# A change to a kernel

A Trainium2 kernel in Tile. Each change is traced through the code before it is run; then its result is given, and at the end why.

## The reference

~~~python
import numpy as np
def setup_inputs():
    batch, seq_len, hidden_dim = 8, 1024, 1024
    intermediate_dim = 4 * hidden_dim
    return {
        "x": np.random.randn(batch, seq_len, hidden_dim).astype(np.float32),
        "w_gate": np.random.randn(hidden_dim, intermediate_dim).astype(np.float32),
        "w_up": np.random.randn(hidden_dim, intermediate_dim).astype(np.float32),
        "w_down": np.random.randn(intermediate_dim, hidden_dim).astype(np.float32),
    }
def reference(x: np.ndarray, w_gate: np.ndarray, w_up: np.ndarray, w_down: np.ndarray) -> np.ndarray:
    gate = x @ w_gate
    up = x @ w_up
    gate = 0.5 * gate * (1 + np.tanh(np.sqrt(2 / np.pi) * (gate + 0.044715 * gate ** 3)))
    h = gate * up
    return (h @ w_down).astype(np.float32)
import numpy as _np_drawn
_drawn = setup_inputs
def setup_inputs():
    _np_drawn.random.seed(177362081)
    return _drawn()
~~~

## The kernel

This version passes the check below.

~~~python
from contextlib import ExitStack
import concourse.bass as bass
import concourse.tile as tile
from concourse import bass_utils, mybir
from concourse._compat import with_exitstack
from concourse.masks import make_identity
FP32 = mybir.dt.float32
BF16 = mybir.dt.bfloat16
@with_exitstack
def kernel_body(
    ctx: ExitStack,
    tc: tile.TileContext,
    x: bass.AP,
    w_gate: bass.AP,
    w_up: bass.AP,
    w_down: bass.AP,
    out: bass.AP,
):
    nc = tc.nc
    x2 = x.flatten_outer_dims()
    out2 = out.flatten_outer_dims()
    M, K = x2.shape
    _, I = w_gate.shape
    H = w_down.shape[1]
    P = 128
    KC = K // P
    IC = I // P
    MT = 512
    NB = 256
    HT = 512
    n_mt = M // MT
    n_nb = I // NB
    n_ns = NB // P
    n_hh = H // HT
    n_m128 = MT // P
    wg_v = w_gate.rearrange("(kc k) n -> k kc n", k=P)
    wu_v = w_up.rearrange("(kc k) n -> k kc n", k=P)
    wd_v = w_down.rearrange("(nc n) h -> n nc h", n=P)
    wg_bf = nc.dram_tensor("geglu_wg_bf", (P, KC, I), BF16, kind="Internal").ap()
    wu_bf = nc.dram_tensor("geglu_wu_bf", (P, KC, I), BF16, kind="Internal").ap()
    const_pool = ctx.enter_context(tc.tile_pool(name="const", bufs=1))
    identity = const_pool.tile([P, P], BF16)
    make_identity(nc, identity)
    wd_pool = ctx.enter_context(tc.tile_pool(name="wd", bufs=1))
    wds_pool = ctx.enter_context(tc.tile_pool(name="wdstage", bufs=1))
    xT_pool = ctx.enter_context(tc.tile_pool(name="xT", bufs=2))
    xld_pool = ctx.enter_context(tc.tile_pool(name="xld", bufs=5))
    xbf_pool = ctx.enter_context(tc.tile_pool(name="xbf", bufs=5))
    wstage_pool = ctx.enter_context(tc.tile_pool(name="wstage", bufs=2))
    wbf_pool = ctx.enter_context(tc.tile_pool(name="wbf", bufs=2))
    hT_pool = ctx.enter_context(tc.tile_pool(name="hT", bufs=1))
    tmp_pool = ctx.enter_context(tc.tile_pool(name="tmp", bufs=4))
    out_pool = ctx.enter_context(tc.tile_pool(name="outsb", bufs=4))
    psum_pool = ctx.enter_context(tc.tile_pool(name="psum", bufs=2, space=bass.MemoryType.PSUM))
    tpsum_pool = ctx.enter_context(tc.tile_pool(name="tpsum", bufs=2, space=bass.MemoryType.PSUM))
    wd_b = wd_pool.tile([P, IC, H], BF16)
    WDC = 4
    for c in range(IC // WDC):
        wd_f = wds_pool.tile([P, WDC, H], FP32, tag="wdf")
        nc.sync.dma_start(out=wd_f, in_=wd_v[:, c * WDC:(c + 1) * WDC, :])
        nc.any.tensor_copy(out=wd_b[:, c * WDC:(c + 1) * WDC, :], in_=wd_f)
    for mi in range(n_mt):
        m0 = mi * MT
        xT_sb = xT_pool.tile([P, KC, MT], BF16, tag="xT")
        xbs = []
        for mm in range(MT // P):
            x_tile = xld_pool.tile([P, K], FP32, tag="xld")
            nc.sync.dma_start(out=x_tile, in_=x2[m0 + mm * P:m0 + (mm + 1) * P, :])
            xb_tile = xbf_pool.tile([P, K], BF16, tag="xbf")
            nc.any.tensor_copy(out=xb_tile, in_=x_tile)
            xbs.append(xb_tile)
        for kc in range(KC):
            tp = tpsum_pool.tile([P, MT], BF16, tag="tps")
            for mm in range(MT // P):
                nc.tensor.transpose(
                    tp[:, mm * P:(mm + 1) * P],
                    xbs[mm][:, kc * P:(kc + 1) * P],
                    identity,
                )
            nc.any.tensor_copy(out=xT_sb[:, kc, :], in_=tp)
        hT_sb = hT_pool.tile([P, IC, MT], BF16, tag="hTsb")
        for nb in range(n_nb):
            nsl = slice(nb * NB, (nb + 1) * NB)
            if mi == 0:
                wg_f = wstage_pool.tile([P, KC, NB], FP32, tag="wsf")
                nc.sync.dma_start(out=wg_f, in_=wg_v[:, :, nsl])
                wg_b = wbf_pool.tile([P, KC, NB], BF16, tag="wgb")
                nc.any.tensor_copy(out=wg_b, in_=wg_f)
                nc.sync.dma_start(out=wg_bf[:, :, nsl], in_=wg_b)
                wu_f = wstage_pool.tile([P, KC, NB], FP32, tag="wsf")
                nc.sync.dma_start(out=wu_f, in_=wu_v[:, :, nsl])
                wu_b = wbf_pool.tile([P, KC, NB], BF16, tag="wub")
                nc.any.tensor_copy(out=wu_b, in_=wu_f)
                nc.sync.dma_start(out=wu_bf[:, :, nsl], in_=wu_b)
            else:
                wg_b = wbf_pool.tile([P, KC, NB], BF16, tag="wgb")
                nc.sync.dma_start(out=wg_b, in_=wg_bf[:, :, nsl])
                wu_b = wbf_pool.tile([P, KC, NB], BF16, tag="wub")
                nc.sync.dma_start(out=wu_b, in_=wu_bf[:, :, nsl])
            for ns in range(n_ns):
                ncidx = nb * n_ns + ns
                pg = psum_pool.tile([P, MT], FP32, tag="pg")
                pu = psum_pool.tile([P, MT], FP32, tag="pu")
                for kc in range(KC):
                    nc.tensor.matmul(
                        pg,
                        wg_b[:, kc, ns * P:(ns + 1) * P],
                        xT_sb[:, kc, :],
                        start=(kc == 0),
                        stop=(kc == KC - 1),
                    )
                for kc in range(KC):
                    nc.tensor.matmul(
                        pu,
                        wu_b[:, kc, ns * P:(ns + 1) * P],
                        xT_sb[:, kc, :],
                        start=(kc == 0),
                        stop=(kc == KC - 1),
                    )
                gl = tmp_pool.tile([P, MT], BF16, tag="gl")
                nc.scalar.activation(
                    gl, pg, mybir.ActivationFunctionType.Gelu_apprx_tanh
                )
                nc.vector.tensor_tensor(
                    hT_sb[:, ncidx, :], gl, pu, mybir.AluOpType.mult
                )
        for m128 in range(n_m128):
            for hh in range(n_hh):
                po = psum_pool.tile([P, HT], FP32, tag="po")
                for ncidx in range(IC):
                    nc.tensor.matmul(
                        po,
                        hT_sb[:, ncidx, m128 * P:(m128 + 1) * P],
                        wd_b[:, ncidx, hh * HT:(hh + 1) * HT],
                        start=(ncidx == 0),
                        stop=(ncidx == IC - 1),
                    )
                ot = out_pool.tile([P, HT], FP32, tag="ot")
                nc.any.tensor_copy(out=ot, in_=po)
                mm0 = m0 + m128 * P
                nc.sync.dma_start(
                    out=out2[mm0:mm0 + P, hh * HT:(hh + 1) * HT], in_=ot
                )
_INS = ['x', 'w_gate', 'w_up', 'w_down']
_OUTS = [((8, 1024, 1024), 'float32')]
def kernel(**inputs):
    import numpy as _np
    import concourse.bacc as _bacc
    import concourse.tile as _tile
    from concourse import mybir as _mybir
    from concourse.bass_utils import run_bass_kernel_spmd as _run
    nc = _bacc.Bacc("TRN2", target_bir_lowering=False, num_devices=1)
    arrays, args = {}, []
    for name in _INS:
        a = _np.ascontiguousarray(inputs[name])
        if a.dtype.kind in "iu":
            a = a.astype(_np.int64)
        arrays[f"in_{name}_dram"] = a
        args.append(nc.dram_tensor(f"in_{name}_dram", a.shape, _mybir.dt.from_np(a.dtype), kind="ExternalInput").ap())
    for i, (shape, dtype) in enumerate(_OUTS):
        dt = _mybir.dt.from_np(_np.dtype(dtype))
        args.append(nc.dram_tensor(f"out_{i}_dram", shape, dt, kind="ExternalOutput").ap())
    with _tile.TileContext(nc) as tc:
        kernel_body(tc, *args)
    r = _run(nc, [arrays], core_ids=[0])
    got = tuple(r.results[0][f"out_{i}_dram"] for i in range(len(_OUTS)))
    return got[0]
~~~

## The check

Each version is built for the chip and then run in the instruction-level simulator with its race detector on. The run must end, and the outputs must be finite and agree with the reference within bounds. A version can fail by a data race, a semaphore race, a deadlock, NaN or inf, wrong values, a read of memory that it has not written, or a refusal by the build. The simulator fills memory that was never written with NaN and refuses most reads of bytes that still belong to an earlier tile. Tile gives a tile its slot at its first write; tiles of one tag take their slots in the order in which the code first writes them, while other ready work may be reordered; a deadlock over slots is found when the kernel is built.

## Change 1, to the kernel above

~~~diff
--- before.py
+++ after.py
@@ -3,9 +3,15 @@
 import concourse.tile as tile
 from concourse import bass_utils, mybir
 from concourse._compat import with_exitstack
-from concourse.masks import make_identity
 FP32 = mybir.dt.float32
-BF16 = mybir.dt.bfloat16
+FP16 = mybir.dt.float16
+ADD = mybir.AluOpType.add
+SUB = mybir.AluOpType.subtract
+MUL = mybir.AluOpType.mult
+GELU = mybir.ActivationFunctionType.Gelu_apprx_tanh
+COPY = mybir.ActivationFunctionType.Copy
+HSC = 1.0 / 16.0
+OSC = 16.0
 @with_exitstack
 def kernel_body(
     ctx: ExitStack,
@@ -19,128 +25,339 @@
     nc = tc.nc
     x2 = x.flatten_outer_dims()
     out2 = out.flatten_outer_dims()
+    P = 128
     M, K = x2.shape
-    _, I = w_gate.shape
+    I = w_gate.shape[1]
     H = w_down.shape[1]
-    P = 128
-    KC = K // P
-    IC = I // P
-    MT = 512
-    NB = 256
-    HT = 512
-    n_mt = M // MT
-    n_nb = I // NB
-    n_ns = NB // P
-    n_hh = H // HT
-    n_m128 = MT // P
-    wg_v = w_gate.rearrange("(kc k) n -> k kc n", k=P)
-    wu_v = w_up.rearrange("(kc k) n -> k kc n", k=P)
+    TOK = 1024
+    MH = 512
+    HH = H // 2
+    KH = K // P // 2
+    NPASS = M // TOK
+    NP = I // P // 2
+    G = MH // P
+    WSRC = 3
+    w_v = [w.rearrange("(kc k) n -> k kc n", k=P) for w in (w_gate, w_up)]
     wd_v = w_down.rearrange("(nc n) h -> n nc h", n=P)
-    wg_bf = nc.dram_tensor("geglu_wg_bf", (P, KC, I), BF16, kind="Internal").ap()
-    wu_bf = nc.dram_tensor("geglu_wu_bf", (P, KC, I), BF16, kind="Internal").ap()
-    const_pool = ctx.enter_context(tc.tile_pool(name="const", bufs=1))
-    identity = const_pool.tile([P, P], BF16)
-    make_identity(nc, identity)
-    wd_pool = ctx.enter_context(tc.tile_pool(name="wd", bufs=1))
-    wds_pool = ctx.enter_context(tc.tile_pool(name="wdstage", bufs=1))
-    xT_pool = ctx.enter_context(tc.tile_pool(name="xT", bufs=2))
-    xld_pool = ctx.enter_context(tc.tile_pool(name="xld", bufs=5))
-    xbf_pool = ctx.enter_context(tc.tile_pool(name="xbf", bufs=5))
-    wstage_pool = ctx.enter_context(tc.tile_pool(name="wstage", bufs=2))
-    wbf_pool = ctx.enter_context(tc.tile_pool(name="wbf", bufs=2))
-    hT_pool = ctx.enter_context(tc.tile_pool(name="hT", bufs=1))
-    tmp_pool = ctx.enter_context(tc.tile_pool(name="tmp", bufs=4))
-    out_pool = ctx.enter_context(tc.tile_pool(name="outsb", bufs=4))
-    psum_pool = ctx.enter_context(tc.tile_pool(name="psum", bufs=2, space=bass.MemoryType.PSUM))
-    tpsum_pool = ctx.enter_context(tc.tile_pool(name="tpsum", bufs=2, space=bass.MemoryType.PSUM))
-    wd_b = wd_pool.tile([P, IC, H], BF16)
-    WDC = 4
-    for c in range(IC // WDC):
-        wd_f = wds_pool.tile([P, WDC, H], FP32, tag="wdf")
-        nc.sync.dma_start(out=wd_f, in_=wd_v[:, c * WDC:(c + 1) * WDC, :])
-        nc.any.tensor_copy(out=wd_b[:, c * WDC:(c + 1) * WDC, :], in_=wd_f)
-    for mi in range(n_mt):
-        m0 = mi * MT
-        xT_sb = xT_pool.tile([P, KC, MT], BF16, tag="xT")
-        xbs = []
-        for mm in range(MT // P):
-            x_tile = xld_pool.tile([P, K], FP32, tag="xld")
-            nc.sync.dma_start(out=x_tile, in_=x2[m0 + mm * P:m0 + (mm + 1) * P, :])
-            xb_tile = xbf_pool.tile([P, K], BF16, tag="xbf")
-            nc.any.tensor_copy(out=xb_tile, in_=x_tile)
-            xbs.append(xb_tile)
-        for kc in range(KC):
-            tp = tpsum_pool.tile([P, MT], BF16, tag="tps")
-            for mm in range(MT // P):
-                nc.tensor.transpose(
-                    tp[:, mm * P:(mm + 1) * P],
-                    xbs[mm][:, kc * P:(kc + 1) * P],
-                    identity,
+    xh = nc.dram_tensor("x_half", (M, K), FP16, kind="Internal").ap()
+    wop = [
+        nc.dram_tensor(f"w_ops{i}", (NP, P, 4096), FP16, kind="Internal").ap()
+        for i in range(2)
+    ]
+    wdop = nc.dram_tensor("wd_ops", (14, P, 8, HH), FP16, kind="Internal").ap()
+    const = ctx.enter_context(tc.tile_pool(name="const", bufs=1))
+    ring = ctx.enter_context(tc.tile_pool(name="ring", bufs=6))
+    tmp = ctx.enter_context(tc.tile_pool(name="tmp", bufs=14))
+    psum = ctx.enter_context(
+        tc.tile_pool(name="psum", bufs=8, space=bass.MemoryType.PSUM)
+    )
+    xq = {
+        n: const.tile([P, KH, MH], FP16, name=f"x_{n}")
+        for n in ("b11", "b12", "b21", "b22", "t1", "t2", "t3", "t4")
+    }
+    hq = {
+        n: const.tile([P, NP, MH], FP16, name=f"h_{n}")
+        for n in ("a11", "a12", "a21", "a22", "s3")
+    }
+    ctx.enter_context(tc.manual_schedule())
+    def cast_x(p):
+        r = slice(p * TOK, (p + 1) * TOK)
+        nc.gpsimd.dma_start(out=xh[r, :], in_=x2[r, :])
+    def transpose_x(p):
+        for n, kh, mh in (("b11", 0, 0), ("b21", 1, 0), ("b12", 0, 1), ("b22", 1, 1)):
+            r0 = p * TOK + mh * MH
+            nc.sync.dma_start_transpose(
+                out=xq[n], in_=xh[r0 : r0 + MH, kh * MH : (kh + 1) * MH]
+            )
+    def sums_x():
+        t = nc.vector.tensor_tensor
+        t(xq["t1"], xq["b12"], xq["b11"], SUB)
+        t(xq["t2"], xq["b22"], xq["t1"], SUB)
+        t(xq["t3"], xq["b22"], xq["b12"], SUB)
+        t(xq["t4"], xq["b21"], xq["t2"], SUB)
+    chunks = {}
+    def raw(c):
+        return c[:, 0:2048].rearrange("p (k n) -> p k n", n=2 * P)
+    def ssum(c):
+        return c[:, 2048:4096].rearrange("p (s k n) -> p s k n", s=4, k=KH)
+    def load_w(p, i):
+        if i >= NP:
+            p, i = p + 1, i - NP
+        if p >= NPASS:
+            return
+        for w in range(2):
+            c = ring.tile([P, 4096], FP16, tag="ring", name="wc")
+            chunks[p, i, w] = c
+            if from_source(p, i):
+                nc.gpsimd.dma_start(
+                    out=raw(c), in_=w_v[w][:, :, i * 2 * P : (i + 1) * 2 * P]
                 )
-            nc.any.tensor_copy(out=xT_sb[:, kc, :], in_=tp)
-        hT_sb = hT_pool.tile([P, IC, MT], BF16, tag="hTsb")
-        for nb in range(n_nb):
-            nsl = slice(nb * NB, (nb + 1) * NB)
-            if mi == 0:
-                wg_f = wstage_pool.tile([P, KC, NB], FP32, tag="wsf")
-                nc.sync.dma_start(out=wg_f, in_=wg_v[:, :, nsl])
-                wg_b = wbf_pool.tile([P, KC, NB], BF16, tag="wgb")
-                nc.any.tensor_copy(out=wg_b, in_=wg_f)
-                nc.sync.dma_start(out=wg_bf[:, :, nsl], in_=wg_b)
-                wu_f = wstage_pool.tile([P, KC, NB], FP32, tag="wsf")
-                nc.sync.dma_start(out=wu_f, in_=wu_v[:, :, nsl])
-                wu_b = wbf_pool.tile([P, KC, NB], BF16, tag="wub")
-                nc.any.tensor_copy(out=wu_b, in_=wu_f)
-                nc.sync.dma_start(out=wu_bf[:, :, nsl], in_=wu_b)
             else:
-                wg_b = wbf_pool.tile([P, KC, NB], BF16, tag="wgb")
-                nc.sync.dma_start(out=wg_b, in_=wg_bf[:, :, nsl])
-                wu_b = wbf_pool.tile([P, KC, NB], BF16, tag="wub")
-                nc.sync.dma_start(out=wu_b, in_=wu_bf[:, :, nsl])
-            for ns in range(n_ns):
-                ncidx = nb * n_ns + ns
-                pg = psum_pool.tile([P, MT], FP32, tag="pg")
-                pu = psum_pool.tile([P, MT], FP32, tag="pu")
-                for kc in range(KC):
-                    nc.tensor.matmul(
-                        pg,
-                        wg_b[:, kc, ns * P:(ns + 1) * P],
-                        xT_sb[:, kc, :],
-                        start=(kc == 0),
-                        stop=(kc == KC - 1),
-                    )
-                for kc in range(KC):
-                    nc.tensor.matmul(
-                        pu,
-                        wu_b[:, kc, ns * P:(ns + 1) * P],
-                        xT_sb[:, kc, :],
-                        start=(kc == 0),
-                        stop=(kc == KC - 1),
-                    )
-                gl = tmp_pool.tile([P, MT], BF16, tag="gl")
-                nc.scalar.activation(
-                    gl, pg, mybir.ActivationFunctionType.Gelu_apprx_tanh
+                nc.sync.dma_start(out=c, in_=wop[w][i])
+    def from_source(p, i):
+        return p < 2 or (p == 2 and i < NP // 2)
+    def keeps(p, i):
+        return (p == 1 and i >= NP // 2) or (p == 2 and i < NP // 2)
+    def sums_w(p, i, w):
+        if i >= NP:
+            p, i = p + 1, i - NP
+        if p >= NPASS or not from_source(p, i):
+            return
+        c = chunks[p, i, w]
+        r, s = raw(c), ssum(c)
+        a11, a12 = r[:, 0:KH, 0:P], r[:, KH : 2 * KH, 0:P]
+        a21, a22 = r[:, 0:KH, P : 2 * P], r[:, KH : 2 * KH, P : 2 * P]
+        t = nc.vector.tensor_tensor
+        t(s[:, 0], a21, a22, ADD)
+        t(s[:, 1], s[:, 0], a11, SUB)
+        t(s[:, 2], a11, a21, SUB)
+        t(s[:, 3], a12, s[:, 1], SUB)
+        if keeps(p, i):
+            nc.sync.dma_start(out=wop[w][i], in_=c)
+    def wd_load(q):
+        st = hq["s3"].rearrange("p a b -> p (a b)")[:, 0:4096]
+        nc.gpsimd.dma_start(
+            out=st.rearrange("p (t h) -> p t h", t=4), in_=wd_v[:, 4 * q : 4 * q + 4, :]
+        )
+    def wd_views():
+        f = hq["s3"].rearrange("p a b -> p (a b)")
+        st = f[:, 0:4096].rearrange("p (j e h) -> p j e h", j=2, e=2)
+        tt = f[:, 4096:8192].rearrange("p (v j h) -> p v j h", v=4, j=2)
+        b11, b12 = st[:, :, 0, 0:HH], st[:, :, 0, HH : 2 * HH]
+        b21, b22 = st[:, :, 1, 0:HH], st[:, :, 1, HH : 2 * HH]
+        return tt, b11, b12, b21, b22
+    def wd_sums(k):
+        tt, b11, b12, b21, b22 = wd_views()
+        t = nc.vector.tensor_tensor
+        if k == 0:
+            t(tt[:, 1], b12, b11, SUB)
+        elif k == 1:
+            t(tt[:, 0], b22, tt[:, 1], SUB)
+        elif k == 2:
+            t(tt[:, 2], b22, b12, SUB)
+        else:
+            t(tt[:, 3], b21, tt[:, 0], SUB)
+    def wd_store(q):
+        tt, b11, b12, b21, b22 = wd_views()
+        nb, o = q // 4, 2 * (q % 4)
+        def dst(v):
+            return wdop[2 * v + nb, :, o : o + 2, :]
+        for v, src in (
+            (0, b11), (1, b21), (5, b22),
+            (2, tt[:, 0]), (3, tt[:, 1]), (4, tt[:, 2]), (6, tt[:, 3]),
+        ):
+            nc.sync.dma_start(out=dst(v), in_=src)
+    dchunks = {}
+    def load_d(p, k):
+        if k >= 14:
+            return
+        c = ring.tile([P, 8, HH], FP16, tag="ring", name="dc")
+        dchunks[p, k] = c
+        nc.sync.dma_start(out=c, in_=wdop[k])
+    SEQ = [
+        ("P1", 0), ("P1", 1), ("P5", 0), ("P6", 0), ("P6", 1), ("P5", 1), ("P7", 0),
+        ("P7", 1), ("P2", 0), ("P4", 0), ("P4", 1), ("P2", 1), ("P3", 0), ("P3", 1),
+    ]
+    def w_operand(c, name):
+        r, s = raw(c), ssum(c)
+        return {
+            "P1": lambda k: r[:, k, 0:P],
+            "P2": lambda k: r[:, KH + k, 0:P],
+            "P4": lambda k: r[:, KH + k, P : 2 * P],
+            "P5": lambda k: s[:, 0, k],
+            "P6": lambda k: s[:, 1, k],
+            "P7": lambda k: s[:, 2, k],
+            "P3": lambda k: s[:, 3, k],
+        }[name]
+    X_OPERAND = {
+        "P1": "b11", "P2": "b21", "P3": "b22", "P4": "t4", "P5": "t1", "P6": "t2", "P7": "t3",
+    }
+    pending = []
+    def pair(p, i, extra):
+        bank = {}
+        t = {}
+        def tl(n):
+            t[n] = tmp.tile([P, MH], FP32, tag="tmp", name="t")
+            return t[n]
+        def product(name, w):
+            b = {"P1": "a", "P6": "a", "P7": "a", "P4": "a", "P5": "b", "P3": "b", "P2": "c"}[name]
+            first = name in ("P1", "P5", "P2")
+            if first:
+                bank[b, w] = psum.tile([P, MH], FP32, tag="ps", name=f"ps_{b}{w}")
+            ps = bank[b, w]
+            lhs = w_operand(chunks[p, i, w], name)
+            rhs = xq[X_OPERAND[name]]
+            for k in range(KH):
+                nc.tensor.matmul(
+                    ps, lhs(k), rhs[:, k, :],
+                    start=(first and k == 0), stop=(k == KH - 1),
+                    skip_group_check=True,
                 )
-                nc.vector.tensor_tensor(
-                    hT_sb[:, ncidx, :], gl, pu, mybir.AluOpType.mult
-                )
-        for m128 in range(n_m128):
-            for hh in range(n_hh):
-                po = psum_pool.tile([P, HT], FP32, tag="po")
-                for ncidx in range(IC):
-                    nc.tensor.matmul(
-                        po,
-                        hT_sb[:, ncidx, m128 * P:(m128 + 1) * P],
-                        wd_b[:, ncidx, hh * HT:(hh + 1) * HT],
-                        start=(ncidx == 0),
-                        stop=(ncidx == IC - 1),
-                    )
-                ot = out_pool.tile([P, HT], FP32, tag="ot")
-                nc.any.tensor_copy(out=ot, in_=po)
-                mm0 = m0 + m128 * P
-                nc.sync.dma_start(
-                    out=out2[mm0:mm0 + P, hh * HT:(hh + 1) * HT], in_=ot
-                )
+        def snap(n, w):
+            nc.scalar.activation(tl((n, w)), bank["a", w], COPY, scale=1.0 if w == 0 else HSC)
+        def add(n, b, w):
+            o = t[n, w]
+            if w == 0:
+                nc.vector.tensor_tensor(o, bank[b, w], o, ADD)
+            else:
+                nc.vector.scalar_tensor_tensor(o, bank[b, w], HSC, o, MUL, ADD)
+        def gelu(n):
+            nc.scalar.activation(t[n, 0], t[n, 0], GELU)
+        def prod(n, h):
+            nc.gpsimd.tensor_tensor(hq[h][:, i, :], t[n, 1], t[n, 0], MUL)
+        def h21():
+            nc.vector.scalar_tensor_tensor(
+                hq["a12"][:, i, :], bank["a", 1], HSC, t["gl21"], MUL, MUL
+            )
+        def gelu21():
+            nc.scalar.activation(tl("gl21"), bank["a", 0], GELU)
+        after = {
+            1: [lambda: snap("s1", 0)],
+            2: [lambda: snap("s1", 1)],
+            4: [lambda: snap("s2", 0)],
+            5: [lambda: snap("s2", 1)],
+            7: [lambda: snap("s3", 0)],
+            8: [lambda: snap("s3", 1), lambda: add("s3", "b", 0)],
+            9: [lambda: gelu("s3"), lambda: add("s3", "b", 1), lambda: add("s1", "c", 0)],
+            10: [gelu21, lambda: prod("s3", "a22"), lambda: gelu("s1")],
+            11: [h21],
+            12: [lambda: add("s1", "c", 1)],
+            13: [lambda: prod("s1", "a11"), lambda: add("s2", "b", 0)],
+            14: [lambda: add("s2", "b", 1)],
+        }
+        for k, (name, w) in enumerate(SEQ, 1):
+            product(name, w)
+            if k == 1:
+                for f in pending:
+                    f()
+                pending.clear()
+            for f in after.get(k, ()):
+                f()
+            for f in extra.get(k, ()):
+                f()
+        pending.extend([lambda: gelu("s2"), lambda: prod("s2", "a21")])
+    def gate_up(p):
+        for i in range(NP):
+            extra = {k: [] for k in range(1, 15)}
+            extra[1].append(lambda i=i: load_w(p, i + 2) if i + 2 < NP else None)
+            if i + 1 < NP:
+                extra[3].append(lambda i=i: sums_w(p, i + 1, 0))
+                extra[5].append(lambda i=i: sums_w(p, i + 1, 1))
+            if p == 0:
+                for q in range(8):
+                    s0 = 21 * q + 2
+                    for ds, f in (
+                        (0, lambda q=q: wd_load(q)),
+                        (14, lambda: wd_sums(0)),
+                        (15, lambda: wd_sums(1)),
+                        (16, lambda: wd_sums(2)),
+                        (17, lambda: wd_sums(3)),
+                        (17, lambda q=q: wd_store(q)),
+                    ):
+                        at, k = divmod(s0 + ds - 1, 14)
+                        if at == i:
+                            extra[k + 1].append(f)
+            if i == 4 and p + 1 < NPASS:
+                extra[2].append(lambda: cast_x(p + 1))
+            if i >= NP - 2:
+                extra[10].append(lambda i=i: load_d(p, 2 * (i - NP + 2)))
+                extra[12].append(lambda i=i: load_d(p, 2 * (i - NP + 2) + 1))
+            pair(p, i, extra)
+    DSEQ = ["P1", "P2", "P6", "P5", "P7", "P3", "P4"]
+    D_OPERAND = {
+        "P1": "a11", "P2": "a12", "P6": "a11", "P5": "a21", "P7": "s3", "P3": "a12", "P4": "a22",
+    }
+    def down(p):
+        bank = {}
+        t = {}
+        todo = []
+        def tl(n):
+            t[n] = tmp.tile([P, HH], FP32, tag="tmp", name="o")
+            return t[n]
+        def store(n, g, mh, hh):
+            r0 = p * TOK + mh * MH + g * P
+            nc.sync.dma_start(out=out2[r0 : r0 + P, hh * HH : (hh + 1) * HH], in_=t[n, g])
+        def snap(n, g):
+            nc.scalar.activation(tl((n, g)), bank["a", g], COPY, scale=OSC)
+        def add(n, b, g):
+            nc.vector.scalar_tensor_tensor(t[n, g], bank[b, g], OSC, t[n, g], MUL, ADD)
+        def hsum(o, a, b, op, r):
+            s = slice(4 * r, 4 * r + 4)
+            nc.vector.tensor_tensor(hq[o][:, s, :], hq[a][:, s, :], hq[b][:, s, :], op)
+        sums = {}
+        for r in range(4):
+            sums["P1", 0, r] = [("s3", "a11", "a21", SUB, r)]
+            sums["P1", 1, r] = [("a21", "a21", "a22", ADD, r)]
+            sums["P2", 0, r] = [("a11", "a21", "a11", SUB, r)]
+            sums["P6", 0, r] = [("a12", "a12", "a11", SUB, r)]
+        for v, name in enumerate(DSEQ):
+            b = {"P1": "a", "P6": "a", "P7": "a", "P4": "a", "P2": "c", "P5": "b", "P3": "b"}[name]
+            first = name in ("P1", "P2", "P5")
+            lhs = hq[D_OPERAND[name]]
+            for nb in range(2):
+                dc = dchunks[p, 2 * v + nb]
+                for g in range(G):
+                    if first and nb == 0:
+                        bank[b, g] = psum.tile([P, HH], FP32, tag="ps", name=f"ps_d{b}{g}")
+                    for n in range(8):
+                        j = 8 * nb + n
+                        nc.tensor.matmul(
+                            bank[b, g],
+                            lhs[:, j, g * P : (g + 1) * P],
+                            dc[:, n, :],
+                            start=(first and j == 0),
+                            stop=(j == NP - 1),
+                            skip_group_check=True,
+                        )
+                    if v == 0 and nb == 0 and g == 0:
+                        for f in pending:
+                            f()
+                        pending.clear()
+                    for f in todo:
+                        f()
+                    todo.clear()
+                    if nb == 1:
+                        if name in ("P1", "P6", "P7"):
+                            s = {"P1": "s1", "P6": "s2", "P7": "s3"}[name]
+                            snap(s, g)
+                            if name == "P7":
+                                add("s3", "b", g)
+                                todo.append(lambda g=g: store("s3", g, 1, 1))
+                        elif name == "P2":
+                            add("s1", "c", g)
+                            todo.append(lambda g=g: store("s1", g, 0, 0))
+                        elif name == "P3":
+                            add("s2", "b", g)
+                            todo.append(lambda g=g: store("s2", g, 0, 1))
+                        elif name == "P4":
+                            snap("o21", g)
+                            todo.append(lambda g=g: store("o21", g, 1, 0))
+                    for s in sums.get((name, nb, g), ()):
+                        hsum(*s)
+                    if nb == 0 and g == 0 and p + 1 < NPASS:
+                        if name == "P1":
+                            transpose_x(p + 1)
+                        if name == "P5":
+                            sums_x()
+                k = 2 * v + nb + 4
+                load_d(p, k)
+                if k in (14, 16):
+                    load_w(p + 1, (k - 14) // 2)
+                if k == 17 and p + 1 < NPASS:
+                    sums_w(p + 1, 0, 0)
+                    sums_w(p + 1, 0, 1)
+        for f in todo:
+            f()
+    cast_x(0)
+    load_w(0, 0)
+    load_w(0, 1)
+    transpose_x(0)
+    sums_x()
+    sums_w(0, 0, 0)
+    sums_w(0, 0, 1)
+    for p in range(NPASS):
+        gate_up(p)
+        down(p)
 _INS = ['x', 'w_gate', 'w_up', 'w_down']
 _OUTS = [((8, 1024, 1024), 'float32')]
 def kernel(**inputs):
~~~

### Trace

1. The hunks, in order.
   - Header: BF16 and `make_identity` go; FP16, op aliases, `HSC = 1/16` and `OSC = 16` arrive.
   - Sizes: TOK 1024, MH 512, KH 4, NP 16, NPASS 8, HH 512.
   - DRAM scratch: `xh`, `wop[2]`, `wdop`.
   - Pools: `const` (8 x tiles, 5 h tiles), `ring` 6, `tmp` 14, `psum` 8, then `manual_schedule()`.
   - x path: gpsimd cast to `xh`, DMA transpose, four differences.
   - w path: `load_w`, `sums_w`, with a store to `wop`.
   - w_down path: `wd_load`, `wd_sums`, `wd_store`, staged in `hq["s3"]`.
   - `pair`/`gate_up`: seven products per matrix, banks a, b, c.
   - `down`: seven products over in-place sums of h.

2. Space. The x tiles take 8 × 4 KiB = 32 KiB, the h tiles 5 × 16 KiB = 80, the ring 6 × 8 KiB = 48, tmp 14 × 2 KiB = 28. That is 188 KiB, below the roughly 208 KiB the Trainium skill gives as usable (SBUF page). PSUM: 8 tiles of 512 fp32, one bank each, all eight banks. This closes.

3. Is the gate/up algebra right? With A = W^T and B = x^T, `sums_w` forms S1 = a21+a22, S2 = S1-a11, S3 = a11-a21, S4 = a12-S2. `sums_x` forms T1 = b12-b11, T2 = b22-T1, T3 = b22-b12 and `t4` = b21-T2, the negated fourth term.
   - Bank a runs P1, P6, P7, P4, so it holds P1, then U2, then U3, then U3+P4, which is C21 because t4 is negated.
   - Bank b holds P5, later P5+P3; bank c holds P2.
   - C11 = s1+P2, C12 = s2+(P5+P3), C22 = s3+P5.
   - `add("s3","b",0)` comes after step 8, when b0 holds only P5 (P3 is step 13). `add("s3","b",1)` comes after step 9, with P5 for w=1 done at step 6.

   Values agree.

4. Destinations. `prod("s1","a11")`, `h21` to a12, s2 to a21 and s3 to a22 transpose the block names: C12 (intermediate half 0, tokens 512..1023) becomes h's a21. `down` treats rows as token halves, so this matches. The up side is scaled by HSC and the output by OSC, net 1. Gate and up have standard deviation near 32; even a product of 40000 becomes 2500, inside fp16 with room for the four-term sums.

5. Accumulation bits. P6 starts with `start=False` on a bank whose P1 began with `start=True`. The Trainium skill says a matmul without first_mm adds where the bit is set, and scalar reads leave the bits alone (PSUM page). No other tile shares the bank, so nothing clears them. `snap("s1",0)` reads a0 after step 1 and P6 writes it at step 4; both go through the same tile, so the write waits for the read. Closed.

6. Operand legality. `nc.gpsimd.tensor_tensor` takes t[n,1] and t[n,0], both SBUF. Each vector instruction has one PSUM input (`bank`) and one SBUF input, at the same start partition. Casting loads are issued from gpsimd, the queue that may cast; the transpose comes from sync on a 2-byte dtype with SBUF destination and 512 rows. All crossbar transposes are on one queue. Whether the helper accepts this 3-D destination is not printed; by shape, [128, 4, 512] holds the 512 × 512 source.

7. Ring slots. At the start chunks 0 and 1 hold 4 slots. Pair i loads i+2 after its first product, so i, i+1, i+2 hold 6, with i-1 already consumed. In pair 8 these are 8, 9, 10. In pair 14 there is no weight load; d0 and d1 join chunks 14 and 15: 6. In pair 15, d2 and d3 take chunk 14's slots: 6. In `down`, d4 follows the first block, taking chunk 15's. At k=14, block 10 is finished, d11..d13 live plus two new weights: 5. At k=16, d13 plus four: 5. No wait depends on a later instruction.

8. PSUM slots. A pair uses 6 of 8; its successor's a0 and a1 use the free two, and b0 follows the finish of the earlier a0 or others. In `down`, P1 takes 4 and P2 takes 4, so all 8 are held. P5 needs 4 more while bank a still lives. Does that cycle? P2's `add("s1","c",g)` is emitted for every g before P6 and P5, so all four c tiles are finished. A strict rotation would hand P5 the live a slots, but slots come from a free pool, so the c slots are taken. Closed.

9. tmp. A pair uses 7, with s2 held into the next pair by `pending`: at most 14 even if two full pairs overlap. In `down`, s1 is stored by the first P6 block, s2 and s3 hold 8, o21 adds 4. The deferred `todo` stores come out one block later, and the final loop flushes the last. Closed.

10. Weight reuse in DRAM. `from_source` covers p<2 and p=2 with i<8. `keeps` stores (1, 8..15) and (2, 0..7). The first `wop` reads are (2,8) onward, saved in pass 1, and (3,0) onward, saved in pass 2. Each store follows the fourth sum, so the whole 4096 columns are written. A missed index would have read unwritten DRAM; none is missed.

11. w_down. Chunk q loads blocks 4q..4q+3; j and e split as block 4q+2j+e, so e is the even/odd half, matching h's inner halves. Stores go to `2*v + nb` at column pair `2*(q % 4)`, pair index 8nb+o+j. The v order 0 b11, 1 b21, 2 T2, 3 T1, 4 T3, 5 b22, 6 -T4 equals DSEQ P1 P2 P6 P5 P7 P3 P4. Timing: s0 = 21q+2, sums at +14..+17, last store at 166, pair 11. The first `load_d` is pair 14. The next load into `st`, 4 steps after the stores, is ordered by tile tracking. `s3` is next written in `down`.

12. In-place sums in `down`. After P1 nb 0, s3 = a11-a21, with the pending a21 write for i=15 emitted first at g=0, ahead of r=3. P1 nb 1: a21 += a22. During P2: a11 = a21-a11 (S2), after all P1 reads of a11. During P6: a12 -= S2, after all P2 reads of a12. P5 reads a21 (S1), P7 s3, P3 a12 (S4), P4 a22. Each operand is whole before its product, and stores go to (0,0), (0,1), (1,1), (1,0) correctly.

13. x for the next pass. `cast_x(p+1)` at pair 4 writes other rows of `xh`. `transpose_x(p+1)` overwrites xq in `down`, after all gate/up matmuls are issued, and `sums_x` precedes the next pass. Tile orders these accesses through xq and `xh`.

14. Weighing. No fault found. The riskiest access is P5's bank allocation in `down` with all eight banks taken, closed by `add("s1", "c", g)` emitted before P5. The remaining doubt is the unseen builder code for manual scheduling and for the 3-D DMA transpose. The forecast is a pass.

Verdict before the run: it passes the check (chance of passing: 85 in 100).

### Result

The version passed the check. It also gave the right result on a Trainium2 chip.

## Why change 1 passed

A near version produced NaN or inf:

~~~text
NonfiniteError: wd_ops has 131072 nan elements, 25%
~~~

From that version to this one:

~~~diff
--- before.py
+++ after.py
@@ -208,5 +208,5 @@
         def h21():
             nc.vector.scalar_tensor_tensor(
-                hq["a21"][:, i, :], bank["a", 1], HSC, t["gl21"], MUL, MUL
+                hq["a12"][:, i, :], bank["a", 1], HSC, t["gl21"], MUL, MUL
             )
         def gelu21():
@@ -236,5 +236,5 @@
             for f in extra.get(k, ()):
                 f()
-        pending.extend([lambda: gelu("s2"), lambda: prod("s2", "a12")])
+        pending.extend([lambda: gelu("s2"), lambda: prod("s2", "a21")])
     def gate_up(p):
         for i in range(NP):
@@ -245,11 +245,17 @@
                 extra[5].append(lambda i=i: sums_w(p, i + 1, 1))
             if p == 0:
-                q, odd = divmod(i, 2)
-                if not odd:
-                    extra[2].append(lambda q=q: wd_load(q))
-                else:
-                    for k in range(4):
-                        extra[6 + k // 2].append(lambda k=k: wd_sums(k))
-                    extra[8].append(lambda q=q: wd_store(q))
+                for q in range(8):
+                    s0 = 21 * q + 2
+                    for ds, f in (
+                        (0, lambda q=q: wd_load(q)),
+                        (14, lambda: wd_sums(0)),
+                        (15, lambda: wd_sums(1)),
+                        (16, lambda: wd_sums(2)),
+                        (17, lambda: wd_sums(3)),
+                        (17, lambda q=q: wd_store(q)),
+                    ):
+                        at, k = divmod(s0 + ds - 1, 14)
+                        if at == i:
+                            extra[k + 1].append(f)
             if i == 4 and p + 1 < NPASS:
                 extra[2].append(lambda: cast_x(p + 1))
~~~

The easiest break is the w_down scratch in pass 0. `load_d` may read a slab of `wdop` only after the four `wd_store(q)` that fill it have been issued, and a read issued earlier waits for no later write. With `s0 = 21 * q + 2`, the q=7 store falls at 21·7+2+17 = 166; `divmod(165, 14)` gives pair 11, product 12. The first `load_d` is in pair 14 at `extra[10]`, so all slabs are complete.

The near version loaded q at even pairs and stored it at odd ones: q=7 was loaded in pair 14 and stored in pair 15 by `extra[8]`. Yet `load_d(p, 2 * (i - NP + 2) + 1)` reads `wdop[1]` in pair 14 at `extra[12]`. A slab has 128·8·512 = 524288 elements; q=7 fills two of its eight columns, 131072, exactly the message's 25%. `wdop[0]` needs only q 0 to 3, stored by pair 7, and the pair 15 loads follow the store. The message names the tensor; slab 1 follows from the count and the order of the loads. Deciding rule: the code's program order plus the check's NaN fill of unwritten memory.

The trace in hindsight. The forecast was right. Step 11 decided it: last store at 166 in pair 11, first `load_d` in pair 14. Step 6 is false in "Each vector instruction has one PSUM input (`bank`) and one SBUF input": `sums_x`, `sums_w`, `wd_sums` and `hsum` have two SBUF inputs and none from PSUM; all start at partition 0, so the same-quadrant need holds. The other recounted numbers stand. Step 6 left the 3-D transpose destination unproved; the build and both runs settle it. Step 8's free-pool claim, used against strict rotation, fits the pass, as a rotation would block P5 behind the live a banks. Step 14 ranked that above the scratch timing.

To carry over. When a kernel spreads filling a DRAM scratch over the iterations of the loop that also prefetches from it, compute the iteration and sub-step of the last store and of the first load for each slab.
